# A change to a kernel

A Trainium2 kernel in raw Bass. Each change is traced through the code before it is run; then its result is given, and at the end why.

## The inputs

From the reference program:

~~~python
D_MODEL = 1024
BATCH = 1
SEQ = 256
DEPTH = 2
GRID_W = 64
CTX_LEN = 256
HEAD_DIM = 64
Q_BLOCK = 128
D_FF = 2816
N_MOD = 9
ROPE_BASE = 10000.0
EPS = 1e-6
NEG = -1e30
A_HEADS = 8
A_KV_HEADS = 2
A_WINDOW = 128
B_HEADS = 4
B_V_DIM = 2 * HEAD_DIM
C_HEADS = 8
C_Q_RANK = 768
C_KV_RANK = 256
C_NOPE = 64
C_ROPE = 32
C_V = 64
D_HEADS = 8
D_WIN_ROWS = 8
D_WIN_COLS = 16
N_EVEN = (DEPTH + 1) // 2
N_ODD = DEPTH // 2
AB_SPLITS = (A_HEADS * HEAD_DIM, B_HEADS * 2 * HEAD_DIM, A_KV_HEADS * HEAD_DIM, A_KV_HEADS * HEAD_DIM, B_HEADS * 2 * HEAD_DIM, B_HEADS * B_V_DIM)
AB_Q_WIDTH = AB_SPLITS[0] + AB_SPLITS[1]
AB_IN = sum(AB_SPLITS)
AB_OUT = A_HEADS * HEAD_DIM + B_HEADS * B_V_DIM
CD_SPLITS = (C_Q_RANK, D_HEADS * HEAD_DIM, C_KV_RANK + C_ROPE, D_HEADS * HEAD_DIM, D_HEADS * HEAD_DIM)
CD_Q_WIDTH = CD_SPLITS[0] + CD_SPLITS[1]
CD_IN = sum(CD_SPLITS)
CD_OUT = C_HEADS * C_V + D_HEADS * HEAD_DIM
NORM_EPS = 1e-6
D_FF_2 = 2752
A_HEADS_2 = 6
A_WIDTH = 384
def setup_inputs(seed=0):
    out = dict(first_inputs(seed))
    for name, value in second_inputs(seed + 1).items():
        if name != "x":
            out[name + "_2"] = value
    return out
def setup_inputs(seed=0):
    import zlib
    import numpy as np
    out = dict(_drawn_inputs(seed))
    spreads = {}
    factors = {'a_q_norm': 8.0,
     'a_k_norm': 8.0,
     'a_sink': 8.0,
     'b_q_norm': 4.565,
     'b_k_norm': 4.424,
     'b_lambda_q1': 6.615,
     'b_lambda_k1': 8.0,
     'b_lambda_q2': 5.075,
     'b_lambda_k2': 7.941,
     'c_q_a_norm': 8.0,
     'c_kv_a_norm': 5.801,
     'c_q_nope_norm': 8.0,
     'c_q_rope_norm': 8.0,
     'c_k_nope_norm': 8.0,
     'c_k_rope_norm': 8.0,
     'd_q_norm': 8.0,
     'd_k_norm': 8.0,
     'd_rpb': 3.79,
     'ffn1_norm_2': 2.958,
     'rwkv_k_k_2': 7.21,
     'rwkv_k_a_2': 4.365,
     'rwkv_ln_w_2': 5.464,
     'rwkv_ln_b_2': 8.0,
     'rwkv_vres_mu_2': 11.185,
     'rwkv_v0_2': 16.687,
     'dsa_kv_norm_2': 6.484,
     'ffn2_norm_2': 4.386,
     'final_norm_2': 7.886}
    for name, (base, spread) in spreads.items():
        noise = np.random.default_rng([zlib.crc32(name.encode()), seed]).standard_normal(out[name].shape)
        drawn = base * np.exp(spread * noise) if base else spread * noise
        out[name] = jnp.asarray(drawn.astype(out[name].dtype))
    for name, factor in factors.items():
        out[name] = (out[name] * factor).astype(out[name].dtype)
    return out
~~~

## The kernel

This version passes the check below. Parts that the changes do not touch are left out, as marked.

~~~python
from contextlib import ExitStack, contextmanager
import numpy as np
import concourse.bass as bass
from concourse import mybir
F32 = mybir.dt.float32
ALU = mybir.AluOpType
ACT = mybir.ActivationFunctionType
AX = mybir.AxisListType
P = 128
D = 1024
KD = D // P
T = 256
TC = 512
CH = 256
CHUNK = KD * CH
WEIGHT_SLOTS = 4
N_MOD = 9
# ... lines 18 to 23 stand in the diff
NEG = -1e30
TAKEN = -3e38
# ... lines 26 to 34 left out
LORA, MV = 9, 25
# ... lines 36 to 38 left out
def param_layout():
# ... lines 40 to 47 left out
    out, at = {}, 0
    for n, w in widths:
# ... lines 50 to 55 stand in the diff
SHARED2 = [("cosr", T), ("sinr", T), ("retm", 4 * 384), ("prodm", 512), ("levelm", LEVELS * 128), ("scanm", 768),
           ("causal", 2 * T)]
class Hand:
    def __init__(self, eng, plan):
        self.eng, self.plan = eng, plan
        self.wait_ge = eng.wait_ge
        self.seen, self.per = {}, {}
        self.turn, self.stages, self.per_turn = None, 0, {}
        self.job = {"A": 0, "V": 0, "chunk": 0, "split": 0}
    def next(self, sem, n=1):
        self.seen[sem] = self.seen.get(sem, 0) + n
        return self.seen[sem] if self.turn is None or not self.per.get(sem) else self.turn * self.per[sem] + self.seen[sem]
    @contextmanager
    def repeat(self, turns, jobs, per=None):
        per = per or {}
        before = dict(self.seen)
        with self.eng.Fori(0, turns) as i:
            self.turn, self.per, self.per_turn = i, per, jobs
            yield i
        for sem, n in self.seen.items():
            assert n - before.get(sem, 0) == per.get(sem, 0), (sem, n - before.get(sem, 0))
        self.turn = None
        for sem, n in per.items():
            self.seen[sem] += n * (turns - 1)
        for kind, n in jobs.items():
            self.job[kind] += n * (turns - 1)
    def take(self, pool):
        self.job[pool] += 1
        return self.job[pool] - 1
    def _turns(self, value, kind="A"):
        return value if self.turn is None else self.turn * (self.per_turn[kind] // 4) + value
    def opens(self, job):
        return self._turns(job // 4 + 1)
    def fills(self, job):
        return self._turns(job // 4 + 1)
    def frees(self, job):
        return self._turns(job // 4 + 2)
    def lands(self, chunk):
        value = 16 * (chunk // WEIGHT_SLOTS + 1)
        return value if self.turn is None else self.turn * (4 * self.per_turn["chunk"]) + value
    def splits(self, chunk):
        return self._turns(chunk // WEIGHT_SLOTS + 2, "chunk")
    def uses(self, split):
        return split if self.turn is None else self.turn * self.per_turn["split"] + split
# ... lines 100 to 105 left out
def build(nc, A, stop=None):
# ... lines 107 to 109 left out
    with ctx:
        def sb(name, shape):
            return ctx.enter_context(nc.sbuf_tensor(name, shape, F32))
        def sem(name):
            return ctx.enter_context(nc.semaphore(name))
# ... lines 115 to 118 left out
        bmod = sb("bmod", [P, 2, 144])
        cT = sb("cT", [P, KD, 32])
# ... lines 121 to 132 left out
        h_lo = over("h_lo", arena_at, [P, KD, TC])
# ... lines 134 to 137 left out
        banks = {p: [ctx.enter_context(nc.psum_tensor(f"bank{p}{b}", [P, 512], F32)) for b in range(4)] for p in "AV"}
        full = {p: [sem(f"full_{p}{b}") for b in range(4)] for p in "AV"}
        freed = {p: [sem(f"freed_{p}{b}") for b in range(4)] for p in "AV"}
        landed = [sem(f"chunk_landed{s}") for s in range(WEIGHT_SLOTS)]
        used = [sem(f"chunk_used{s}") for s in range(WEIGHT_SLOTS)]
        s_par, s_x, s_tab, s_tab2 = sem("params_in"), sem("x_in"), sem("tables1_in"), sem("tables2_in")
        s_bias, s_biasroom, s_room = sem("biases_in"), sem("biases_room"), sem("tables2_room")
        s_out, s_vdone = sem("out_stored"), sem("out_ready")
        v_self, a_self, pe_self = sem("vector_step"), sem("scalar_step"), sem("tensor_step")
        v_pe, a_pe = sem("vector_made_operand"), sem("scalar_made_operand")
        v_a, a_v = sem("vector_made_for_scalar"), sem("scalar_made_for_vector")
        v_g, g_pe = sem("vector_made_for_pool"), sem("pool_made_operand")
        mod_turn = sem("modulation_turn")
        x_made, h_made = sem("x_tiles_made"), sem("h_tile_made")
        head_summed = sem("index_head_summed")
        split_used, hi_made = sem("split_used"), sem("leading_part_made")
        plan = {"writer": None}
        def par(name, i=0, n=1, rows=slice(0, P)):
            at = PK[name][0] + i
            return pk[rows, at:at + n]
        cat = {}
# ... lines 159 to 177 left out
        squares, _ = room(0, KD, TC)
        silb, _end = room(20480, 4, TC)
        hid32, _end = room(_end, 2, TC)
        rsum, _ = room(22528, TC)
        assert _end <= 24064
        cond_rows, _ = room(0, 4, CH)
        side_mods, _ = room(24064, 4 * N_MOD * 4)
        side_rows, _ = room(24064 + 4 * N_MOD * 4, 2, CH)
        def groups(n):
            return [(0, 0)] if n == T else [(0, 0), (1, T)]
        def pe_norm(pe, n):
            pe.stage()
            j = pe.take("V")
            pe.wait_ge(freed["V"][j % 4], pe.opens(j))
            bank = banks["V"][j % 4]
            stream.let_go()
            for k in range(KD):
                if k % 2 == 0:
# ... lines 196 to 214 stand in the diff
                out = silb[:, k % 4, :] if split else hT[:, k, :]
                if affine:
                    for g, o in groups(n):
                        ins = act.eng.activation(out[:, o:o + T], out[:, o:o + T], ACT.Identity,
                                                 bias=mods[:, 8 * (affine - 1) + k, g:g + 1],
                                                 scale=mods[:, 8 * affine + k, g:g + 1])
                if split:
                    if affine:
                        ins.then_inc(a_self, 1)
                        act.wait_ge(a_self, act.next(a_self))
                    act.eng.activation(h_hi[:, k, 0:n], out[:, 0:n], ACT.Copy).then_inc(a_v, 1)
                else:
                    ins.then_inc(h_made, 1)
        def act_first(act, S, i):
            c, sp = plan[S["name"]]["chunk"] + i, plan[S["name"]]["split"] + i
# ... lines 230 to 251 left out
        def pe_split(pe, S, chunk, out, cols, tokens, rows=False, first=False):
# ... lines 253 to 266 left out
        def pe_split_tile(pe, S, chunk, c, w, n, first=False):
            j = pe.take("A")
            pe.wait_ge(freed["A"][j % 4], pe.opens(j))
            pe_split(pe, S, chunk, banks["A"][j % 4][0:w, 0:n], slice(c, c + w), slice(0, n),
                     first=first).then_inc(full["A"][j % 4], 1)
        def pe_split_rows(pe, S, chunk, c, w, n):
            for tt in range(n // P):
                j = pe.take("A")
                pe.wait_ge(freed["A"][j % 4], pe.opens(j))
                pe_split(pe, S, chunk, banks["A"][j % 4][:, 0:w], slice(c, c + w), slice(tt * P, tt * P + P),
                         rows=True).then_inc(full["A"][j % 4], 1)
        def act_hi(act, ahead):
            c, sp = act.job["chunk"] + ahead, act.job["split"] + ahead
            act.wait_ge(landed[c % WEIGHT_SLOTS], act.lands(c))
            if sp:
                act.wait_ge(split_used, act.uses(sp))
            act.eng.activation(w_hi[:, sp % 2, :], ring[:, c % WEIGHT_SLOTS, :], ACT.Copy).then_inc(hi_made, 1)
        def vec_lo(v, ahead):
            c, sp = v.job["chunk"] + ahead, v.job["split"] + ahead
            v.wait_ge(hi_made, v.next(hi_made))
            v.eng.tensor_tensor(w_lo[:, sp % 2, :], ring[:, c % WEIGHT_SLOTS, :], w_hi[:, sp % 2, :].bitcast(F32),
                                ALU.subtract).then_inc(used[c % WEIGHT_SLOTS], 1)
        def act_root(act, job, out, over, eps):
            act.wait_ge(full["V"][job % 4], act.fills(job))
            bank = banks["V"][job % 4]
# ... lines 292 to 300 stand in the diff
            v.wait_ge(v_self, v.next(v_self))
            for k in range(KD + 2 * bool(split)):
                if k < KD:
                    out = silb[:, k % 4, 0:n] if split else hT[:, k, 0:n]
                    if affine:
                        ins = v.eng.tensor_tensor(out, xT[:, k, 0:n], rsum[:, 0:n], ALU.mult)
                    else:
                        ins = v.eng.scalar_tensor_tensor(out, xT[:, k, 0:n], par(gain, k), rsum[:, 0:n], ALU.mult, ALU.mult)
                    if affine or split:
                        ins.then_inc(v_self, 1)
                        v.wait_ge(v_self, v.next(v_self))
                        v.eng.sem_inc(v_a, 1)
                    elif gain != "final":
                        ins.then_inc(h_made, 1)
                if split and k >= 2:
                    v.wait_ge(a_v, v.next(a_v))
                    v.eng.tensor_tensor(split["h_lo"][:, k - 2, 0:n], silb[:, (k - 2) % 4, 0:n], h_hi[:, k - 2, 0:n].bitcast(F32),
                                        ALU.subtract).then_inc(h_made, 1)
            if gain == "final":
                ins.then_inc(s_vdone, 1)
        class Stream:
            def __init__(self):
                self.pending, self.held = None, None
            def next(self, pe):
                c = pe.job["chunk"]
                pe.job["chunk"] += 1
                pe.wait_ge(landed[c % WEIGHT_SLOTS], pe.lands(c))
                self.pending, self.held = self.held, c % WEIGHT_SLOTS
                return ring[:, c % WEIGHT_SLOTS, :]
            def mm(self, pe, out, lhsT, rhs, start, stop):
                ins = pe.eng.matmul(out, lhsT, rhs, start=start, stop=stop)
                if self.pending is not None:
                    ins.then_inc(used[self.pending], 1)
                    self.pending = None
                return ins
            def let_go(self):
                self.pending, self.held = self.held, None
        stream = Stream()
        def by_k(chunk, kt=KD, w=CH):
            return chunk[:, 0:kt * w].rearrange("p (k c) -> p k c", k=kt)
        def segment(cols):
            out = []
            for c in range(0, cols, CH):
                tiles = [(q, min(P, cols - c - q)) for q in range(0, min(CH, cols - c), P)]
# ... lines 345 to 352 stand in the diff
                hi, lo = w
                a, b = rhs
                pairs = ((lo, a), (hi, b), (hi, a))
                for q, (l, r) in enumerate(pairs):
                    ins = pe.eng.matmul(out, l[wc], r, start=start and q == 0, stop=stop and q == 2)
                    if first and q == 0:
                        ins.then_inc(split_used, 1)
                return ins
            def run(cols):
# ... lines 362 to 368 stand in the diff
                    if kind == "down":
                        if jobs is None:
                            jobs = []
                            for p in "AAAAVVVV":
                                j = pe.take(p)
                                pe.wait_ge(freed[p][j % 4], pe.opens(j))
                                jobs.append((p, j))
                            hidden_at = 0
                        pe.wait_ge(v_pe, pe.next(v_pe))
                    pe.wait_ge(used[c % WEIGHT_SLOTS], pe.splits(c))
                    if kind == "down":
                        w = [m[:, b, :].rearrange("p (r c) -> p r c", r=2) for m in (w_hi, w_lo)]
                        for q, (_, rows) in enumerate(tiles):
# ... lines 382 to 391 left out
                    w = [m[:, b, :].rearrange("p (k c) -> p k c", k=KD) for m in (w_hi, w_lo)]
                    p = "A" if kind == "gate" else "V"
                    for q, (col, width) in enumerate(tiles):
                        j = pe.take(p)
                        pe.wait_ge(freed[p][j % 4], pe.opens(j))
                        for k in range(KD):
                            if i == 0 and q == 0:
                                pe.wait_ge(h_made, h_tiles[k])
# ... lines 400 to 415 stand in the diff
                        for _, w in tiles:
                            j = act.take("A")
                            act.wait_ge(full["A"][j % 4], act.fills(j))
                            act.eng.activation(silb[0:w, j % 4, 0:n], banks["A"][j % 4][0:w, 0:n],
                                               ACT.Silu).then_inc(freed["A"][j % 4], 1)
                    if kind == "up":
                        for q, (_, w) in enumerate(tiles):
                            act.wait_ge(v_a, act.next(v_a))
# ... lines 424 to 446 stand in the diff
                                            ALU.mult).then_inc(freed["V"][jv % 4], 1)
                        v.wait_ge(freed["V"][jv % 4], v.frees(jv))
                        v.eng.sem_inc(v_a, 1)
                    for q, (_, w) in enumerate(tiles):
                        v.wait_ge(a_v, v.next(a_v))
                        v.eng.tensor_tensor(hid_lo[0:w, at, 0:n], hid32[0:w, q, 0:n], hid_hi[0:w, at, 0:n].bitcast(F32),
                                            ALU.subtract).then_inc(v_self, 1)
                        v.wait_ge(v_self, v.next(v_self))
# ... lines 455 to 461 stand in the diff
            for c, (p, j) in enumerate(jobs):
                v.wait_ge(full[p][j % 4], v.fills(j))
                bank = banks[p][j % 4]
                for g, o in groups(n):
                    s = 0.5 if m is None else 1.0 if m == "one" else mods[:, 8 * m + c, g:g + 1]
                    ins = v.eng.scalar_tensor_tensor(xT[:, c, o:o + T], bank[:, o:o + T], s, xT[:, c, o:o + T],
                                                     ALU.mult, ALU.add)
                ins.then_inc(freed[p][j % 4], 1)
                v.wait_ge(freed[p][j % 4], v.frees(j))
                if last and c % 2:
                    v.eng.sem_inc(x_made, 1)
        def pe_tiles(pe, chunk, kt, plan_, rhs_of, first=False):
            for q, (c, w, n) in enumerate(plan_):
                j = pe.take("A")
                pe.wait_ge(freed["A"][j % 4], pe.opens(j))
# ... lines 477 to 490 left out
        def act_out(act, dst, rows=slice(0, P), width=None, func=ACT.Copy, bias=None, scale=1.0, skip=0):
# ... lines 492 to 494 left out
            src = bank[rows, skip:width]
            if len(dst.shape) == 3:
                src = src.rearrange("p (a b) -> p a b", a=dst.shape[1])
# ... lines 498 to 516 left out
                    for q in range(len(it["tiles"])):
                        ins = pe.eng.matmul(bank[:, 0:it["n"]], ones[it["size"]], sq[i % 2][:, q * it["n"]:(q + 1) * it["n"]],
                                            start=q == 0, stop=q == len(it["tiles"]) - 1)
# ... lines 520 to 522 left out
                for tile in it["tiles"]:
# ... lines 524 to 535 left out
                    rot[i - 1] = [base + q for q in range(len(items[i - 1]["tiles"]))]
                    base += len(items[i - 1]["tiles"])
            return norm, rot, base
        def act_heads(act, items, sq, rt):
            act.stage()
            norm, _, _ = heads_jobs(items, act.job["V"])
# ... lines 542 to 549 left out
                for q, tile in enumerate(items[i]["tiles"]):
# ... lines 551 to 559 left out
        def vec_heads(v, items, rt, inv_t, rot_t):
            v.stage()
            norm, rot, end = heads_jobs(items, v.job["V"])
# ... lines 563 to 570 left out
                    for q, tile in enumerate(it["tiles"]):
# ... lines 572 to 576 left out
                        elif q == len(it["tiles"]) - 1:
# ... lines 578 to 580 left out
                    for _ in it["tiles"]:
                        v.eng.sem_inc(v_pe, 1)
            def rotate(i):
                it = items[i]
                n = it["n"]
                for q, tile in enumerate(it["tiles"]):
                    v.wait_ge(full["V"][rot[i][q] % 4], v.fills(rot[i][q]))
                    bank = banks["V"][rot[i][q] % 4]
                    _, cos, sin = it["rot"]
                    v.eng.tensor_tensor(rot_t[:, 0:n], bank[:, 0:n], cat[sin][:, 0:n], ALU.mult).then_inc(freed["V"][rot[i][q] % 4], 1)
# ... lines 591 to 602 left out
        def item(tiles, n, size, over=None, gains=None, rot=None):
            return {"tiles": tiles, "n": n, "size": size, "over": over or size, "gains": gains, "rot": rot}
# ... lines 605 to 628 left out
        def pe_att(pe, gs, W, side=0):
            pe.stage()
            us = flat(gs)
            for st in att_steps(gs, side):
                u = st["front"]
                if u is not None:
                    for parts in us[u][2]["maps"]:
                        j = pe.take("V")
                        pe.wait_ge(freed["V"][j % 4], pe.opens(j))
                        bank = banks["V"][j % 4]
                        for i, (q, k) in enumerate(parts):
# ... lines 640 to 652 stand in the diff
                    j = pe.take("A")
                    pe.wait_ge(freed["A"][j % 4], pe.opens(j))
                    bank = banks["A"][j % 4]
                    pe.wait_ge(v_pe, pe.next(v_pe))
# ... lines 657 to 659 left out
                if st["group"] is not None:
                    g = st["group"]
                    pe.wait_ge(freed["A"][turned % 4], pe.frees(turned))
                    jo = pe.take("A")
                    pe.wait_ge(freed["A"][jo % 4], pe.opens(jo))
# ... lines 665 to 667 left out
                    for c, val in enumerate(gs[g]["vals"]):
                        ins = pe.eng.matmul(bank[r, 0:n], val, W["pT"][:, g % 2, c, 0:n], start=c == 0,
                                            stop=c == len(gs[g]["vals"]) - 1)
                    ins.then_inc(full["A"][jo % 4], 1)
# ... lines 672 to 684 stand in the diff
            act.stage()
            us = flat(gs)
            jobs, end = att_jobs(gs, act.job["A"], side)
            scores = act.job["V"]
            for st in att_steps(gs, side):
                u = st["front"]
                if st["rows"] is not None:
                    c, j = st["rows"], jobs["rows", st["rows"]]
                    act.job["chunk"] += 1
                    act.wait_ge(full["A"][j % 4], act.fills(j))
                    act.eng.activation(side_rows[:, c % 2, :], banks["A"][j % 4][:, 0:CH], ACT.Copy).then_inc(freed["A"][j % 4], 1)
# ... lines 696 to 733 left out
        def vec_att(v, gs, W, side=0):
            v.stage()
            us = flat(gs)
            jobs, end = att_jobs(gs, v.job["A"], side)
            v.job["chunk"] += side
            for u in range(len(us) + DEEP - 1):
# ... lines 740 to 765 left out
                if done >= 0:
# ... lines 767 to 771 left out
                    st = W["st"]
# ... lines 773 to 847 left out
        bias1, _ = room(16000, 16, T)
# ... lines 849 to 902 left out
        gate, s1 = room(s1, 3, T)
# ... lines 904 to 920 left out
        U, _ = room(s3 - 2 * 12 * P, 384)
        SA, _ = room(s3 - 2 * 12 * P + 384, 384)
        S, _ = room(s3 - 2 * 12 * P + 768, 2, 192)
# ... lines 924 to 949 left out
        def pe_mod(pe):
            pe.stage()
            stream.let_go()
            pe.wait_ge(a_pe, pe.next(a_pe))
            jm = pe.take("V")
# ... lines 955 to 961 stand in the diff
                    j = pe.take("A")
                    pe.wait_ge(freed["A"][j % 4], pe.opens(j))
                    for k in range(KD):
                        g = slice(32 * (k % 4), 32 * (k % 4) + 32)
# ... lines 966 to 969 left out
                for c, j in enumerate(jobs):
                    pe.wait_ge(freed["A"][j % 4], pe.frees(j))
                    for t in range(2):
                        ins = stream.mm(pe, banks["V"][jm % 4][:, bass.ds(i * 16 + 4 * c + 2 * t, 2)],
                                        cond_rows[:, c, t * P:(t + 1) * P], cat["sel"], True, True)
                ins.then_inc(mod_turn, 1)
# ... lines 976 to 982 stand in the diff
                    act.wait_ge(full["A"][j % 4], act.fills(j))
                    act.eng.activation(cond_rows[:, c, :], banks["A"][j % 4][:, 0:CH], ACT.Copy).then_inc(freed["A"][j % 4], 1)
# ... lines 985 to 1000 stand in the diff
            pe.stage()
            for c in range(KD):
                if c % 2 == 0:
                    w = by_k(stream.next(pe))
                p = "A" if c < 4 else "V"
                j = pe.take(p)
                pe.wait_ge(freed[p][j % 4], pe.opens(j))
# ... lines 1008 to 1033 left out
        def act_mix0(act):
            act.stage()
            items = rope_items0()
            norm, _, _ = heads_jobs(items, act.job["V"])
# ... lines 1038 to 1099 left out
        def act_mix1(act):
            act.stage()
            items = items1a()
            norm, _, _ = heads_jobs(items, act.job["V"])
# ... lines 1104 to 1451 left out
        def vec_mix2(v, l):
# ... lines 1453 to 1485 left out
                E.tensor_scalar(w2[:, t, :], bank[:, 0:T], 1e-24, None, ALU.max).then_inc(freed["V"][j % 4], 1)
# ... lines 1487 to 1540 left out
                E.tensor_tensor(k_[:, t, :], bank[:, 0:T], v_[:, t, :], ALU.mult).then_inc(freed["V"][j % 4], 1)
# ... lines 1542 to 1557 left out
            for lev in range(LEVELS):
# ... lines 1559 to 1570 left out
                for m in ([Xh, XTh] if lev < LEVELS - 1 else [XTh]):
                    for q in range(3):
# ... lines 1573 to 1575 left out
                        dst = m[:, 2 * q:2 * q + 2, :]
                        E.tensor_tensor(dst, dst, bank[:, :].rearrange("p (a b) -> p a b", a=2), ALU.add).then_inc(freed["V"][j % 4], 1)
# ... lines 1578 to 1592 left out
                    E.tensor_copy(dst[o, :], bank[o, 0:384]).then_inc(freed["V"][j % 4], 1)
# ... lines 1594 to 1602 left out
                    E.tensor_tensor(S1, bank[:, 0:192], S[:, ci % 2, :], ALU.add).then_inc(freed["V"][j % 4], 1)
# ... lines 1604 to 1617 left out
                E.scalar_tensor_tensor(yr[:, t, :], bank[:, 0:T], -1.0 / 64, yr[:, t, :], ALU.mult, ALU.add).then_inc(freed["V"][j % 4], 1)
# ... lines 1619 to 1662 left out
        def _(eng):
            pe = Hand(eng, plan)
            plan["writer"] = pe
            for p in "AV":
                for b in range(4):
                    eng.sem_inc(freed[p][b], 1)
            eng.wait_ge(s_par, 16 * 4)
            pe.wait_ge(v_pe, pe.next(v_pe))
            j = pe.take("V")
            pe.wait_ge(freed["V"][j % 4], pe.opens(j))
            bank = banks["V"][j % 4]
# ... lines 1674 to 1686 stand in the diff
                pe_norm(pe, TC)
                pe_mix0(pe)
            ffn("f0b", TC, F1)
            ffn("f1a", TC, F1)
# ... lines 1691 to 1705 left out
        def _(eng):
            act = Hand(eng, plan)
            for dst, src in ((pk, "pack"), (const, "const"), (bmod, "bmod"), (cT, "cT")):
                eng.dma_start(dst[:], A[src]).then_inc(s_par, 16)
            eng.dma_start(xT[:], A["xT"]).then_inc(s_x, 16)
            eng.dma_start(shared[:, 0:sum(w for _, w in SHARED)], A["tab1"]).then_inc(s_tab, 16)
            eng.wait_ge(s_par, 16 * 4)
            act.wait_ge(v_a, act.next(v_a))
            eng.activation(small[:, 5:7], small[:, 5:7], ACT.Exp).then_inc(a_v, 1)
            eng.activation(cT[:], cT[:], ACT.Silu).then_inc(a_self, 1)
            act.wait_ge(a_self, act.next(a_self))
# ... lines 1717 to 1728 stand in the diff
                act.stage()
            ffn("f0b", TC, F1, 7)
            ffn("f1a", TC, F1, 1)
# ... lines 1732 to 1746 left out
        def _(eng):
# ... lines 1748 to 1751 left out
            v.eng.tensor_tensor(small[:, 3:4], lam[:, 2:3], lam[:, 3:4], ALU.mult).then_inc(v_pe, 1)
            eng.tensor_scalar(small[:, 4:5], par("sub"), 1.0 - LAM_INIT, None, ALU.mult)
            j = v.take("V")
            v.wait_ge(full["V"][j % 4], v.fills(j))
            bank = banks["V"][j % 4]
            eng.tensor_copy(small[:, 5:7], bank[:, 0:2]).then_inc(freed["V"][j % 4], 1)
            v.wait_ge(freed["V"][j % 4], v.frees(j))
            eng.sem_inc(v_a, 1)
            v.wait_ge(a_v, v.next(a_v))
            eng.tensor_tensor(small[:, 7:8], small[:, 5:6], small[:, 6:7], ALU.subtract).then_inc(v_self, 1)
            v.wait_ge(v_self, v.next(v_self))
# ... lines 1763 to 1783 stand in the diff
                eng.sem_inc(s_biasroom, 1)
                vec_mix1(v)
                eng.sem_inc(s_room, 1)
            ffn("f1b", T, F1, 7, None, 8)
            if on("g0a"):
                eng.wait_ge(s_tab2, 16)
            for l in range(2):
# ... lines 1791 to 1794 left out
                ffn(f"g{l}b", T, F2, None, f"n2_{l}", None)
            if on("end"):
                vec_norm(v, T, None, "final")
        @block.gpsimd
        def _(eng):
            g = Hand(eng, plan)
            if on("mix0"):
                pool_rest(g, SPLIT0, 9)
            if on("mix1"):
                eng.wait_ge(s_biasroom, 1)
                eng.dma_start(bias1, A["bias"]).then_inc(s_bias, 16)
# ... lines 1806 to 1808 left out
            for l in range(2):
                if on(f"mix{2 + l}"):
                    pool_rest(g, SPLIT2[l], 14)
                    first = plan[f"mix{2 + l}"] + 30 + (12 if l else 9) + 6
                    g.wait_ge(v_g, g.next(v_g))
                    for lev in range(LEVELS):
                        if lev:
                            g.wait_ge(full["A"][(first + 3 * lev - 1) % 4], g.fills(first + 3 * lev - 1))
# ... lines 1817 to 1821 left out
        def _(eng):
# ... lines 1823 to 1847 left out
def _columns(chunks, w, width=CH):
    kt = w.shape[0] // P
    for c in range(0, w.shape[1], width):
        part = w[:, c:c + width]
        out = np.zeros((P, kt, width), np.float32)
        out[:, :, :part.shape[1]] = part.reshape(kt, P, -1).transpose(1, 0, 2)
        flat = np.zeros((P, CHUNK), np.float32)
        flat[:, :kt * width] = out.reshape(P, -1)
        chunks.append(flat)
def _rows(chunks, w):
    for r in range(0, w.shape[0], CH):
        out = np.zeros((2, P, D), np.float32)
# ... lines 1860 to 1870 stand in the diff
    heads = np.arange(512).reshape(8, 64)
# ... lines 1872 to 1878 stand in the diff
            pairs = np.concatenate([np.concatenate([heads[h], heads[h + 4]]) for h in range(4)])
            _columns(ch, np.concatenate([aq[:, pairs], bq, ak, bk, av, bv], axis=1))
            _columns(ch, I["w_mod"][1])
# ... lines 1882 to 1922 left out
    for n, value in (("one", 1.0), ("eps", EPS), ("gn_eps", GN_EPS)):
# ... lines 1924 to 1962 left out
def _tables():
# ... lines 1964 to 1966 left out
    first = np.concatenate([am, *_axial(16), *_axial(8)], axis=1).astype(f32)
# ... lines 1968 to 1996 left out
    I = {n: np.asarray(a) for n, a in inputs.items()}
    first, second = _tables()
# ... lines 1999 to 2010 left out
    A = {n: nc.dram_tensor(f"in_{n}", a.shape, F32, kind="ExternalInput").ap() for n, a in arrays.items()}
# ... lines 2012 to 2016 left out
~~~

## The check

Each version is built for the chip and then run in the instruction-level simulator with its race detector on. The run must end, and the outputs must be finite and agree with the reference within bounds. A version can fail by a data race, a semaphore race, a deadlock, NaN or inf, wrong values, a read of memory that it has not written, or a refusal by the build. The simulator fills memory that was never written with NaN and refuses most reads of bytes that still belong to an earlier tile.

## Change 1, to the kernel above

~~~diff
--- before.py
+++ after.py
@@ -18,6 +18,9 @@
 F1, F2 = 2816, 2752
 SEG = 1024
 SEG_TURNS = 2
+BESIDE = 8
+MOD_FIRST = 3
+MOD_CH = D // CH
 FR = mybir.dt.float32r
 EPS = 1e-6
 GN_EPS = 64e-5
@@ -50,6 +53,9 @@
         out[n] = (at, w)
         at += w
     return out, at
+def beside(cols):
+    n = 2 * -(-cols // CH)
+    return [1 + (0 < q <= BESIDE - n) for q in range(n)]
 CONST = [("ident", 128), ("ones128", 128), ("ones64", 128), ("ones32", 128), ("rot32", 128), ("rot16", 128),
          ("rot8", 128), ("sel", 2)]
 SHARED = [("amask", 512), ("cosh", TC), ("sinh", TC), ("cosm", TC), ("sinm", TC)]
@@ -196,19 +202,20 @@
                     pe.wait_ge(a_pe, pe.next(a_pe))
                 ins = stream.mm(pe, bank[:, 0:n], ones[128], squares[:, k, 0:n], k == 0, k == KD - 1)
             ins.then_inc(full["V"][j % 4], 1)
-        FFN = {"h_lo": h_lo}
+        FFN = {"h_lo": h_lo, "ahead": 0}
+        FFN_SIDE = {"h_lo": h_lo, "ahead": 1}
         SPLIT0 = {"name": "split0", "hi": w_hi, "h_lo": over("mix0_h_lo", arena_at + 4 * 16384, [P, KD, TC]),
                   "lo": [over("mix0_w_lo0", arena_at + 4 * (ARENA - CHUNK), [P, CHUNK]),
                          over("mix0_w_lo1", arena_at + 4 * 20480, [P, CHUNK])]}
         def act_norm(act, n, affine, split=None):
             act.stage()
-            if split is FFN:
-                act_hi(act, 0)
+            if split in (FFN, FFN_SIDE):
+                act_hi(act, split["ahead"])
             for k in range(0, KD, 2):
                 act.wait_ge(x_made, act.next(x_made))
                 act.eng.activation(squares[:, k:k + 2, 0:n], xT[:, k:k + 2, 0:n], ACT.Square).then_inc(a_pe, 1)
             act_root(act, act.take("V"), rsum[:, 0:n], D, par("eps"))
-            if split and split is not FFN:
+            if split and split not in (FFN, FFN_SIDE):
                 act_first(act, split, 0)
             for k in range(KD if affine or split else 0):
                 act.wait_ge(v_a, act.next(v_a))
@@ -292,9 +299,9 @@
             act.eng.activation(out, bank[:, 0:out.shape[1]], ACT.Sqrt, bias=eps, scale=1.0 / over).then_inc(freed["V"][job % 4], 1)
         def vec_norm(v, n, affine=None, gain=None, split=None):
             v.stage()
-            if split is FFN:
+            if split in (FFN, FFN_SIDE):
                 v.seen[hi_made] = v.job["split"]
-                vec_lo(v, 0)
+                vec_lo(v, split["ahead"])
             j = v.take("V")
             v.wait_ge(freed["V"][j % 4], v.frees(j))
             v.eng.reciprocal(rsum[:, 0:n], rsum[:, 0:n]).then_inc(v_self, 1)
@@ -345,8 +352,28 @@
                 out += [("gate", tiles), ("up", tiles)]
             return out + [("down", [(q, min(P, cols - c - q)) for q in range(0, min(CH, cols - c), P)])
                           for c in range(0, cols, CH)]
-        PER_SEG = {"A": 12, "V": 12, "chunk": 12, "split": 12}
-        def pe_ffn(pe, n, f):
+        def per_segment(side):
+            return {"A": 12 + 2 * BESIDE * side, "V": 12, "chunk": 12 + BESIDE * side, "split": 12}
+        def sides(cols, side):
+            return (beside(cols) if side else []) + [0] * 12
+        def pe_side_rows(pe):
+            w = by_k(stream.next(pe))
+            j = pe.take("A")
+            pe.wait_ge(freed["A"][j % 4], pe.opens(j))
+            for k in range(KD):
+                g = slice(32 * (k % 4), 32 * (k % 4) + 32)
+                ins = stream.mm(pe, banks["A"][j % 4][g, 0:CH], cT[:, k, :], w[:, k, :], k < 4, k >= 4)
+            ins.then_inc(full["A"][j % 4], 1)
+            return j
+        def pe_side_sums(pe, rows, i):
+            pe.wait_ge(freed["A"][rows % 4], pe.frees(rows))
+            j = pe.take("A")
+            pe.wait_ge(freed["A"][j % 4], pe.opens(j))
+            for t in range(2):
+                ins = stream.mm(pe, banks["A"][j % 4][:, 2 * t:2 * t + 2], side_rows[:, i % 2, t * P:(t + 1) * P],
+                                cat["sel"], True, True)
+            ins.then_inc(full["A"][j % 4], 1)
+        def pe_ffn(pe, n, f, side=False):
             pe.stage()
             h_tiles = [pe.next(h_made) for _ in range(KD)]
             def products(out, w, wc, rhs, start, stop, first):
@@ -362,7 +389,14 @@
                 hidden_at = 0
                 jobs = None
                 chunks = segment(cols)
+                waiting, turned = [], 0
                 for i, (kind, tiles) in enumerate(chunks):
+                    for q, rows in enumerate(waiting):
+                        if q == 0:
+                            stream.let_go()
+                        pe_side_sums(pe, rows, turned)
+                        turned += 1
+                    waiting = [pe_side_rows(pe) for _ in range(sides(cols, side)[i])]
                     c, b = pe.job["chunk"], pe.job["split"] % 2
                     pe.job["chunk"] += 1
                     pe.job["split"] += 1
@@ -400,16 +434,32 @@
                             ins = products(banks[p][j % 4][0:width, 0:n], w, (slice(0, P), k, slice(col, col + width)),
                                            [m[:, k, 0:n] for m in (h_hi, h_lo)], k == 0, k == KD - 1, q == 0 and k == 0)
                         ins.then_inc(full[p][j % 4], 1)
-            with pe.repeat(SEG_TURNS, PER_SEG, {v_pe: 4}):
+            with pe.repeat(SEG_TURNS, per_segment(side), {v_pe: 4}):
                 run(SEG)
             run(f - SEG_TURNS * SEG)
-        def act_ffn(act, n, f):
+        def act_ffn(act, n, f, side=False):
             act.stage()
             def run(cols, end):
                 at, chunks = 0, segment(cols)
+                b = sides(cols, side)
+                rows, turned = 0, 0
                 for i, (kind, tiles) in enumerate(chunks):
+                    for _ in range(b[i - 1] if i else 0):
+                        j = act.take("A")
+                        act.wait_ge(full["A"][j % 4], act.fills(j))
+                        at_ = 4 * (MOD_FIRST * MOD_CH + turned)
+                        dst = side_mods[:, at_ + 4 * BESIDE * SEG_TURNS:at_ + 4 * BESIDE * SEG_TURNS + 4] if act.turn is None else \
+                            side_mods[:, bass.ds(act.turn * (4 * BESIDE) + at_, 4)]
+                        act.eng.activation(dst, banks["A"][j % 4][:, 0:4], ACT.Copy).then_inc(freed["A"][j % 4], 1)
+                        turned += 1
+                    for _ in range(b[i]):
+                        j = act.take("A")
+                        act.wait_ge(full["A"][j % 4], act.fills(j))
+                        act.eng.activation(side_rows[:, rows % 2, :], banks["A"][j % 4][:, 0:CH], ACT.Copy).then_inc(freed["A"][j % 4], 1)
+                        rows += 1
+                    act.job["chunk"] += b[i]
                     if not end or i < len(chunks) - 1:
-                        act_hi(act, 1)
+                        act_hi(act, 1 + (b[i + 1] if i < len(chunks) - 1 else b[0]))
                     act.job["chunk"] += 1
                     act.job["split"] += 1
                     if kind == "gate":
@@ -424,23 +474,27 @@
                             act.eng.activation(hid_hi[0:w, at, 0:n], hid32[0:w, q, 0:n], ACT.Copy).then_inc(a_v, 1)
                             at += 1
                 act.job["A"] += 4
-            with act.repeat(SEG_TURNS, PER_SEG, {v_a: 8}):
+            with act.repeat(SEG_TURNS, per_segment(side), {v_a: 8}):
                 run(SEG, False)
             run(f - SEG_TURNS * SEG, True)
-        def vec_ffn(v, n, f, m):
+        def vec_ffn(v, n, f, m, side=False):
             v.stage()
             def run(cols, end):
                 at, chunks = 0, segment(cols)
-                a0 = v.job["A"]
+                b = sides(cols, side)
                 for i, (kind, tiles) in enumerate(chunks):
+                    v.job["chunk"] += b[i]
+                    v.job["A"] += b[i] + (b[i - 1] if i else 0)
                     if not end or i < len(chunks) - 1:
-                        vec_lo(v, 1)
+                        vec_lo(v, 1 + (b[i + 1] if i < len(chunks) - 1 else b[0]))
                     v.job["chunk"] += 1
                     v.job["split"] += 1
+                    if kind == "gate":
+                        gates = [v.take("A") for _ in tiles]
                     if kind != "up":
                         continue
                     for q, (_, w) in enumerate(tiles):
-                        jv, ja = v.take("V"), v.take("A")
+                        jv, ja = v.take("V"), gates[q]
                         v.wait_ge(freed["A"][ja % 4], v.frees(ja))
                         v.wait_ge(full["V"][jv % 4], v.fills(jv))
                         v.eng.tensor_tensor(hid32[0:w, q, 0:n], silb[0:w, ja % 4, 0:n], banks["V"][jv % 4][0:w, 0:n],
@@ -455,7 +509,7 @@
                         at += 1
                     v.eng.sem_inc(v_pe, 1)
                 add_to_x(v, [("A", v.take("A")) for _ in range(4)] + [("V", v.take("V")) for _ in range(4)], n, m, end)
-            with v.repeat(SEG_TURNS, PER_SEG, {hi_made: 12, a_v: 8, v_self: 8}):
+            with v.repeat(SEG_TURNS, per_segment(side), {hi_made: 12, a_v: 8, v_self: 8}):
                 run(SEG, False)
             run(f - SEG_TURNS * SEG, True)
         def add_to_x(v, jobs, n, m, last):
@@ -640,13 +694,7 @@
                             ins = pe.eng.matmul(bank[:, 0:us[u][2]["nk"]], q, k, start=i == 0, stop=i == len(parts) - 1)
                         ins.then_inc(full["V"][j % 4], 1)
                 if st["rows"] is not None:
-                    w = by_k(stream.next(pe))
-                    jr = pe.take("A")
-                    pe.wait_ge(freed["A"][jr % 4], pe.opens(jr))
-                    for k in range(KD):
-                        g = slice(32 * (k % 4), 32 * (k % 4) + 32)
-                        ins = stream.mm(pe, banks["A"][jr % 4][g, 0:CH], cT[:, k, :], w[:, k, :], k < 4, k >= 4)
-                    ins.then_inc(full["A"][jr % 4], 1)
+                    jr = pe_side_rows(pe)
                 if st["turned"] is not None:
                     u = st["turned"]
                     un = us[u][2]
@@ -672,13 +720,7 @@
                 if st["turned"] is not None:
                     turned = j
                 if st["sums"] is not None:
-                    pe.wait_ge(freed["A"][rows % 4], pe.frees(rows))
-                    js = pe.take("A")
-                    pe.wait_ge(freed["A"][js % 4], pe.opens(js))
-                    for t in range(2):
-                        ins = pe.eng.matmul(banks["A"][js % 4][:, 2 * t:2 * t + 2], side_rows[:, st["sums"] % 2, t * P:(t + 1) * P],
-                                            cat["sel"], start=True, stop=True)
-                    ins.then_inc(full["A"][js % 4], 1)
+                    pe_side_sums(pe, rows, st["sums"])
                 if st["rows"] is not None:
                     rows = jr
         def act_att(act, gs, W, side=0):
@@ -955,7 +997,7 @@
             pe.wait_ge(freed["V"][jm % 4], pe.opens(jm))
             if stream.pending is not None:
                 stream.mm(pe, banks["V"][jm % 4][0:32, 0:32], cT[:, 0, :], cT[:, 0, :], True, True)
-            with pe.repeat(9, {"A": 4, "chunk": 4}) as i:
+            with pe.repeat(MOD_FIRST, {"A": 4, "chunk": 4}) as i:
                 jobs = []
                 for c in range(4):
                     w = by_k(stream.next(pe))
@@ -976,7 +1018,7 @@
             pe.eng.sem_inc(full["V"][jm % 4], 1)
         def act_mod(act):
             act.stage()
-            with act.repeat(9, {"A": 4, "chunk": 4}):
+            with act.repeat(MOD_FIRST, {"A": 4, "chunk": 4}):
                 for c in range(4):
                     j = act.take("A")
                     act.job["chunk"] += 1
@@ -985,16 +1027,18 @@
         def vec_mod(v):
             v.stage()
             j = v.take("V")
-            v.wait_ge(mod_turn, v.next(mod_turn, N_MOD))
-            vec_mods(v, 0, banks["V"][j % 4][:, 0:144])
+            v.wait_ge(mod_turn, v.next(mod_turn, MOD_FIRST))
+            vec_mods(v, 0, banks["V"][j % 4], 0, MOD_FIRST)
             v.eng.sem_inc(freed["V"][j % 4], 1)
-        def vec_mods(v, l, src):
+        def vec_mods(v, l, src, first, end):
             m2 = mods[:, :, :].rearrange("p a b -> p (a b)")
-            v.eng.tensor_tensor(m2, src, bmod[:, l, :], ALU.add).then_inc(v_self, 1)
+            r = slice(16 * first, 16 * end)
+            v.eng.tensor_tensor(m2[:, r], src[:, r], bmod[:, l, r], ALU.add).then_inc(v_self, 1)
             v.wait_ge(v_self, v.next(v_self))
             for m, add, mul in ((1, 1.0, 1.0), (4, 1.0, 1.0), (7, 1.0, 1.0), (2, 0.0, 0.5), (8, 0.0, 0.5)):
-                seg = m2[:, 16 * m:16 * m + 16]
-                ins = v.eng.tensor_scalar(seg, seg, add, mul, ALU.add, ALU.mult)
+                if first <= m < end:
+                    seg = m2[:, 16 * m:16 * m + 16]
+                    ins = v.eng.tensor_scalar(seg, seg, add, mul, ALU.add, ALU.mult)
             ins.then_inc(v_self, 1)
             v.wait_ge(v_self, v.next(v_self))
         def pe_out(pe, n, rhs_of):
@@ -1674,13 +1718,13 @@
             eng.matmul(bank[:, 0:2], ones[128], small[:, 2:4], start=True, stop=True).then_inc(full["V"][j % 4], 1)
             def splits_from(pe, name):
                 plan[name] = {"chunk": pe.job["chunk"], "split": pe.job["split"], "h": pe.seen[h_made] + KD}
-            def ffn(name, n, f):
+            def ffn(name, n, f, side=False):
                 if on(name):
                     pe_norm(pe, n)
-                    pe_ffn(pe, n, f)
+                    pe_ffn(pe, n, f, side)
             if on("mod0"):
                 pe_mod(pe)
-            ffn("f0a", TC, F1)
+            ffn("f0a", TC, F1, True)
             if on("mix0"):
                 eng.wait_ge(s_tab, 16)
                 splits_from(pe, "split0")
@@ -1717,12 +1761,12 @@
             if on("mod0"):
                 eng.sem_inc(a_pe, 1)
                 act_mod(act)
-            def ffn(name, n, f, m):
+            def ffn(name, n, f, m, side=False):
                 if on(name):
-                    act_norm(act, n, m, split=FFN)
-                    act_ffn(act, n, f)
+                    act_norm(act, n, m, split=FFN_SIDE if side else FFN)
+                    act_ffn(act, n, f, side)
             eng.wait_ge(s_x, 16)
-            ffn("f0a", TC, F1, 1)
+            ffn("f0a", TC, F1, 1, True)
             if on("mix0"):
                 act_norm(act, TC, 4, SPLIT0)
                 act_mix0(act)
@@ -1763,21 +1807,24 @@
             eng.tensor_scalar(small[:, 1:2], small[:, 7:8], LAM_INIT, -1.0, ALU.add, ALU.mult).then_inc(v_self, 1)
             v.wait_ge(v_self, v.next(v_self))
             eng.wait_ge(s_x, 16)
-            def ffn(name, n, f, affine, gain, m):
+            def ffn(name, n, f, affine, gain, m, side=False):
                 if on(name):
-                    vec_norm(v, n, affine, gain, split=FFN)
-                    vec_ffn(v, n, f, m)
+                    vec_norm(v, n, affine, gain, split=FFN_SIDE if side else FFN)
+                    vec_ffn(v, n, f, m, side)
             if on("mod0"):
                 vec_mod(v)
             eng.sem_inc(x_made, KD // 2)
-            ffn("f0a", TC, F1, 1, None, 2)
+            ffn("f0a", TC, F1, 1, None, 2, True)
             if on("mix0"):
                 eng.wait_ge(s_tab, 16)
+                j = v.job["A"] - 5
+                v.wait_ge(freed["A"][j % 4], v.frees(j))
+                vec_mods(v, 0, side_mods, MOD_FIRST, N_MOD)
                 vec_norm(v, TC, 4, split=SPLIT0)
                 vec_mix0(v)
             ffn("f0b", TC, F1, 7, None, 8)
             if on("mod1"):
-                vec_mods(v, 1, side_mods)
+                vec_mods(v, 1, side_mods, 0, N_MOD)
             ffn("f1a", TC, F1, 1, None, 2)
             if on("mix1"):
                 vec_norm(v, TC, 4)
@@ -1860,11 +1907,15 @@
         part = w[r:r + CH]
         out.reshape(-1, D)[:part.shape[0]] = part
         chunks.append(out.transpose(1, 0, 2).reshape(P, -1))
-def _ffn(chunks, g, u, d):
+def _ffn(chunks, g, u, d, side=None):
     for s in range(0, g.shape[1], SEG):
-        for c in range(s, min(s + SEG, g.shape[1]), CH):
-            _columns(chunks, g[:, c:c + CH])
-            _columns(chunks, u[:, c:c + CH])
+        n = min(SEG, g.shape[1] - s)
+        before = beside(n) if side else []
+        for q, c in enumerate(range(s, s + n, CH)):
+            for i, w in enumerate((g, u)):
+                for _ in range(before[2 * q + i] if side else 0):
+                    chunks.append(side.pop(0))
+                _columns(chunks, w[:, c:c + CH])
         _rows(chunks, d[s:s + SEG])
 def _stream(I):
     ch = []
@@ -1872,7 +1923,9 @@
     for l in range(2):
         if l == 0:
             _columns(ch, I["w_mod"][0])
-        _ffn(ch, I["ffn1_w_gate"][l], I["ffn1_w_up"][l], I["ffn1_w_down"][l])
+            side = ch[MOD_FIRST * MOD_CH:]
+            del ch[MOD_FIRST * MOD_CH:]
+        _ffn(ch, I["ffn1_w_gate"][l], I["ffn1_w_up"][l], I["ffn1_w_down"][l], None if l else side)
         if l == 0:
             w = I["ab_w_in"][0]
             aq, bq, ak, av, bk, bv = np.split(w, np.cumsum([512, 512, 128, 128, 512]), axis=1)
~~~

### Trace

1. The hunks, in order.
- Constants `BESIDE = 8`, `MOD_FIRST = 3`, `MOD_CH = 4`, and `beside(cols)`.
- `FFN["ahead"] = 0`, `FFN_SIDE["ahead"] = 1`. `act_norm` and `vec_norm` pass `split["ahead"]` to `act_hi` and `vec_lo` (`w_hi`, `w_lo`, `ring`, `hi_made`, `split_used`, `used`).
- `per_segment`, `sides`, `pe_side_rows` and `pe_side_sums` (A banks, `side_rows`, stream bookkeeping).
- `pe_ffn`, `act_ffn`, `vec_ffn`: side chunks between split chunks, new look-ahead `1 + b[...]`, gate jobs kept in `gates`, `side_mods` written.
- `pe_att` uses the helpers.
- `pe_mod`, `act_mod`, `vec_mod`: 3 turns instead of 9. `vec_mods` works on a range.
- Calls: `f0a` with side, `vec_mods(v, 0, side_mods, 3, 9)` before mix0's norm.
- Host packing `_ffn`, `_stream`.

2. Chunk counts. `beside(1024)`: n = 8, so eight entries of 1, sum 8. Last segment, 2816 - 2048 = 768 columns: n = 6, entries [1, 2, 2, 1, 1, 1], sum 8. Three segments take 24 chunks, and 36 - 12 = 24 remain after `del ch[MOD_FIRST * MOD_CH:]`. The host pops side chunks before each gate or up chunk by the same list. Order and number match.

3. Loop strides. Per turn of a 1024 segment: A = 8 gate + 4 down + 16 side = 28, V = 12, chunks 20, splits 12. 28 and 20 divide by 4, so bank and slot indices are the same on each turn. `lands` advances 80 = 16 * 5 per turn. Vector's body adds 16 side, 8 from `gates` and 4 in `add_to_x`, also 28. Closed.

4. A job order, last segment, base 0. PE: row 0, gates 1 and 2; sum 3, rows 4 and 5; sums 6 and 7, rows 8 and 9, gates 10 and 11; sums 12 and 13, row 14. ScalarE's loops follow the same order: sums of `b[i - 1]`, rows of `b[i]`, gate. `silb[:, j % 4]` may now meet an earlier gate's slot, but the ACT "up" step waits `v_a` for both tiles first, and Vector raises it only after its product is complete. Closed.

5. Release of side chunks. In `Stream.next`, `self.pending, self.held = self.held, ...`; a second row chunk's first matmul raises `used` for the first, and `let_go` before the sums lets the first sum matmul raise it for the last. The Trainium skill's TensorE page says matmuls start and complete in program order, so the slot's reads are over by then. Closed.

6. Could the ring block with b = 2? At i = 0 of the last segment the split chunk is 1 and ACT wants chunk 4, in slot 0 of chunk 0. Chunk 0 is released by sum job 3, which needs row 0's free, raised before ACT's `act_hi`, and job -1's free by `add_to_x`. At i = 1 chunk 7 needs chunk 3, released by sum job 6, which needs job 2 freed earlier. No cycle in the chunk dimension.

7. The split dimension of the same look-ahead. The line is `c, sp = act.job["chunk"] + ahead, act.job["split"] + ahead`. It is printed and no hunk alters it; `vec_lo` has the same line. So `ahead` moves the split number as well as the chunk number. Does a side chunk count as a split? No: `per_segment` gives `"split": 12`, and `pe.job["split"] += 1` comes once per gate, up or down chunk. Which split does the first call name?

8. First call, `f0a`. After three turns `act.job["chunk"]` = 12 and `act.job["split"]` = 0, since modulation makes no split. `act_norm(..., split=FFN_SIDE)` starts with `act_hi(act, split["ahead"])`, ahead = 1. Then c = 13, the right first gate chunk, but sp = 1 where PE uses `b = pe.job["split"] % 2` = 0. The condition `if sp:` is now true, so ACT executes `act.wait_ge(split_used, act.uses(sp))`, that is `split_used >= 1`. In the passing code ahead = 0 gave sp = 0 and no wait.

9. Who can raise `split_used` to 1? In `products`, `if first and q == 0: ins.then_inc(split_used, 1)`, on the first product of a split chunk. For `f0a` that is behind `pe_norm`, and there `pe.wait_ge(a_pe, pe.next(a_pe))` needs the Square activations. Those are issued on ACT after `act_hi`, behind the blocked wait. The product also waits `h_made` for a normalised tile, which ACT writes later in the same function. `pe_split` belongs to mix0 and later, after `f0a` on PE.

10. Might the semaphore begin at 1? Some lines are left out. The printed protocol speaks against it: `uses` returns `split` itself, and for sp = 1 in the old code the value 1 means split 0's first product has completed. A seed would let sp = 2 pass at 2 after only split 0's first product, while split 0 is still read from slot 0. `if sp:` exists because split 0 has no earlier increment. The printed PE seeding loop raises only `freed[p][b]`. The wait therefore has no supplier.

11. The cycle: ACT waits for PE's first split product; PE waits for ACT's squares. Vector first runs `v.wait_ge(hi_made, v.next(hi_made))` in `vec_lo`, whose increment is on the ACT copy after the blocked wait, so Vector stops too. No schedule avoids it, because each wait stands in program order on its queue.

12. What would follow without the block? `w_hi[:, 1, :]` would hold the first weights while PE reads `w_hi[:, 0, :]`. At i = 0, ahead = 1 + 1 gives sp = 2, waiting for `split_used >= 2` before split 1 exists: a second circular wait. Both come later than step 11.

13. `vec_mods` over ranges. First call: columns 0:48 of the V bank, written by three turns of 16, with m = 1 and 2. Second: 48:144 of `side_mods`. ACT writes 48 + 4 * turned, plus 32 per turn, with +64 in the last segment, ending at 144. m = 4, 7 and 8 are adjusted. `v.job["A"] - 5` is the last sum job, just before four down jobs. The indices close.

14. `SPLIT0`'s `mix0_w_lo0` begins at `ARENA - CHUNK`; `ARENA` and the pool's waits are left out, so whether it covers `side_mods` is not decided. It lies after `f0a` in any case.

15. Build side. `split in (FFN, FFN_SIDE)` compares dicts of different length for `SPLIT0`, so no element comparison arises. The dynamic `bass.ds` output has the form `pe_mod` already uses. The `repeat` assertions hold: `hi_made` 12, `a_v` 8, `v_self` 8, `v_a` 8, `v_pe` 4. No refusal for shape or space is visible.

16. Ranking. The first and certain fault is `split_used >= 1` at the head of `f0a`'s norm on ACT, caused by `ahead` shifting the split index with the chunk index. The wrong `w_hi` slots and the possible arena overlap lie behind it. The forecast is a hang in the first feed-forward part, with ACT, PE and Vector waiting on one another.

Verdict before the run: it deadlocks (chance of passing: 3 in 100).

### Result

The version deadlocked.

~~~text
DeadlockException: Deadlock detected!
simulate(): machine quiescent with 53 timeline(s) still parked — deadlock:
  core 0 I-15733: parked on SemWait { wait: SyncWait { sync_type: semaphore, id: 146, ant_name: Some("split_used"), wait_mode: sem_ge_imm, wait_value: Some(1), wait_reg: None }, receive_overhead_ns: 8 }
  core 0 I-197: parked on SemWait { wait: SyncWait { sync_type: semaphore, id: 137, ant_name: Some("scalar_made_operand"), wait_mode: sem_ge_imm, wait_value: Some(2), wait_reg: None }, receive_overhead_ns: 29 }
[cut]
~~~

## Trying a fix

Steps 7 to 11 found it: I-15733 is ScalarE's `split_used` >= 1, and I-197 is TensorE's `scalar_made_operand` >= 2 in `pe_norm`. Side chunks must shift only the chunk index. A related slip is mended: V-bank waits advance by `per_turn["A"] // 4`, now 7 instead of 3.

~~~diff
--- before.py
+++ after.py
@@ -91,10 +91,10 @@
     def _turns(self, value, kind="A"):
         return value if self.turn is None else self.turn * (self.per_turn[kind] // 4) + value
-    def opens(self, job):
-        return self._turns(job // 4 + 1)
-    def fills(self, job):
-        return self._turns(job // 4 + 1)
-    def frees(self, job):
-        return self._turns(job // 4 + 2)
+    def opens(self, job, pool="A"):
+        return self._turns(job // 4 + 1, pool)
+    def fills(self, job, pool="A"):
+        return self._turns(job // 4 + 1, pool)
+    def frees(self, job, pool="A"):
+        return self._turns(job // 4 + 2, pool)
     def lands(self, chunk):
         value = 16 * (chunk // WEIGHT_SLOTS + 1)
@@ -211,5 +211,5 @@
             act.stage()
             if split in (FFN, FFN_SIDE):
-                act_hi(act, split["ahead"])
+                act_hi(act, 0, split["ahead"])
             for k in range(0, KD, 2):
                 act.wait_ge(x_made, act.next(x_made))
@@ -283,12 +283,12 @@
                 pe_split(pe, S, chunk, banks["A"][j % 4][:, 0:w], slice(c, c + w), slice(tt * P, tt * P + P),
                          rows=True).then_inc(full["A"][j % 4], 1)
-        def act_hi(act, ahead):
-            c, sp = act.job["chunk"] + ahead, act.job["split"] + ahead
+        def act_hi(act, ahead, beside_=0):
+            c, sp = act.job["chunk"] + ahead + beside_, act.job["split"] + ahead
             act.wait_ge(landed[c % WEIGHT_SLOTS], act.lands(c))
             if sp:
                 act.wait_ge(split_used, act.uses(sp))
             act.eng.activation(w_hi[:, sp % 2, :], ring[:, c % WEIGHT_SLOTS, :], ACT.Copy).then_inc(hi_made, 1)
-        def vec_lo(v, ahead):
-            c, sp = v.job["chunk"] + ahead, v.job["split"] + ahead
+        def vec_lo(v, ahead, beside_=0):
+            c, sp = v.job["chunk"] + ahead + beside_, v.job["split"] + ahead
             v.wait_ge(hi_made, v.next(hi_made))
             v.eng.tensor_tensor(w_lo[:, sp % 2, :], ring[:, c % WEIGHT_SLOTS, :], w_hi[:, sp % 2, :].bitcast(F32),
@@ -302,5 +302,5 @@
             if split in (FFN, FFN_SIDE):
                 v.seen[hi_made] = v.job["split"]
-                vec_lo(v, split["ahead"])
+                vec_lo(v, 0, split["ahead"])
             j = v.take("V")
             v.wait_ge(freed["V"][j % 4], v.frees(j))
@@ -406,5 +406,5 @@
                             for p in "AAAAVVVV":
                                 j = pe.take(p)
-                                pe.wait_ge(freed[p][j % 4], pe.opens(j))
+                                pe.wait_ge(freed[p][j % 4], pe.opens(j, p))
                                 jobs.append((p, j))
                             hidden_at = 0
@@ -428,5 +428,5 @@
                     for q, (col, width) in enumerate(tiles):
                         j = pe.take(p)
-                        pe.wait_ge(freed[p][j % 4], pe.opens(j))
+                        pe.wait_ge(freed[p][j % 4], pe.opens(j, p))
                         for k in range(KD):
                             if i == 0 and q == 0:
@@ -460,5 +460,5 @@
                     act.job["chunk"] += b[i]
                     if not end or i < len(chunks) - 1:
-                        act_hi(act, 1 + (b[i + 1] if i < len(chunks) - 1 else b[0]))
+                        act_hi(act, 1, b[i + 1] if i < len(chunks) - 1 else b[0])
                     act.job["chunk"] += 1
                     act.job["split"] += 1
@@ -487,5 +487,5 @@
                     v.job["A"] += b[i] + (b[i - 1] if i else 0)
                     if not end or i < len(chunks) - 1:
-                        vec_lo(v, 1 + (b[i + 1] if i < len(chunks) - 1 else b[0]))
+                        vec_lo(v, 1, b[i + 1] if i < len(chunks) - 1 else b[0])
                     v.job["chunk"] += 1
                     v.job["split"] += 1
@@ -497,8 +497,8 @@
                         jv, ja = v.take("V"), gates[q]
                         v.wait_ge(freed["A"][ja % 4], v.frees(ja))
-                        v.wait_ge(full["V"][jv % 4], v.fills(jv))
+                        v.wait_ge(full["V"][jv % 4], v.fills(jv, "V"))
                         v.eng.tensor_tensor(hid32[0:w, q, 0:n], silb[0:w, ja % 4, 0:n], banks["V"][jv % 4][0:w, 0:n],
                                             ALU.mult).then_inc(freed["V"][jv % 4], 1)
-                        v.wait_ge(freed["V"][jv % 4], v.frees(jv))
+                        v.wait_ge(freed["V"][jv % 4], v.frees(jv, "V"))
                         v.eng.sem_inc(v_a, 1)
                     for q, (_, w) in enumerate(tiles):
@@ -515,5 +515,5 @@
         def add_to_x(v, jobs, n, m, last):
             for c, (p, j) in enumerate(jobs):
-                v.wait_ge(full[p][j % 4], v.fills(j))
+                v.wait_ge(full[p][j % 4], v.fills(j, p))
                 bank = banks[p][j % 4]
                 for g, o in groups(n):
@@ -522,5 +522,5 @@
                                                      ALU.mult, ALU.add)
                 ins.then_inc(freed[p][j % 4], 1)
-                v.wait_ge(freed[p][j % 4], v.frees(j))
+                v.wait_ge(freed[p][j % 4], v.frees(j, p))
                 if last and c % 2:
                     v.eng.sem_inc(x_made, 1)
~~~

The first call now names chunk 13 and split 0, so it waits for no product; later calls name the next split and skip the side chunks. V banks advance 3 counts a turn and A banks 7, matching 12 and 28 jobs. The remaining risk is `mix0_w_lo0`: the left-out value of `ARENA` may place it over `side_mods`, which Vector reads before the norm while Pool may already write. That keeps the chance moderate. Chance of passing: 66 in 100.

The patched version failed with a data race.

~~~text
RaceCondition: Single-core race (core 0)
WRITE(mix0_w_lo0_56) without proper synchronization with prior op READ(arena) which is DVE instruction #152, but this WRITE is only synchronized with DVE instructions through #151.
Prior Instruction I-20191 : DVE TensorTensor wait:S[freed_A1]>=24 out=[dt.float32@mods_set+48:[[144, 128], [1, 96]]] in=[dt.float32@arena_set+24112:[[25616, 128], [1, 96]], dt.float32@bmod_set+48:[[288, 128], [1, 96]]] op=AluOpType.add  update:S[vector_step]++1
Current Instruction I-26007 :  PL TensorTensor wait:S[leading_part_made]>=34 out=[dt.float32r@mix0_w_lo0_56_set:[[2048, 128], [1, 2048]]] in=[dt.float32@ring_set+2048:[[8192, 128], [1, 2048]], dt.float32@w_hi_53_set:[[4096, 128], [1, 2048]]] op=AluOpType.subtract  update:S[chunk_used1]++1
  F
~~~

### A second try, on top of the first

The first fault is gone: `f0a` has run, and a fault it hid shows. Vector's add I-20191 in the second `vec_mods` reads `side_mods` at 24064 + 48 = 24112. The arena row is 25616 wide, so `mix0_w_lo0` likely starts at 25616 - 2048 = 23568 and covers it. Pool's I-26007 writes there after `leading_part_made` >= 34. `F1` makes 12 + 12 + 9 = 33 copies, so the 34th comes from `act_first` in mix0's `act_norm`, ahead of its first `v_a` wait. ScalarE therefore promises nothing about Vector's read. The change put that read before mix0. ScalarE must wait for Vector's modulation before the norm, and Pool inherits that order through `hi_made`. One matched `v_a` pair leaves the other split norms untouched.

~~~diff
--- before.py
+++ after.py
@@ -1769,4 +1769,5 @@
             ffn("f0a", TC, F1, 1, True)
             if on("mix0"):
+                act.wait_ge(v_a, act.next(v_a))
                 act_norm(act, TC, 4, SPLIT0)
                 act_mix0(act)
@@ -1821,4 +1822,5 @@
                 v.wait_ge(freed["A"][j % 4], v.frees(j))
                 vec_mods(v, 0, side_mods, MOD_FIRST, N_MOD)
+                v.eng.sem_inc(v_a, 1)
                 vec_norm(v, TC, 4, split=SPLIT0)
                 vec_mix0(v)
~~~

`vec_mods` waits for its own steps, so the new increment follows the read, and Pool's write now follows it through ScalarE. No circle forms: Vector needs only ScalarE's last sum copy, TensorE's down products and the tables before it. Each side gains one `v_a` count outside any loop. What remains is a left-out line that depends on the old count, or another reader of the shared arena bytes. Chance of passing: 80 in 100.

The patched version passed the check.

The run confirms that the three mends suffice together for this check; it was not run on a chip, and the `pool` argument was tested by no run alone. The patch cures the race but orders more than needed: ScalarE's squares and root for mix0 now wait for Vector's tables and modulation, though a wait just before `act_first` would do. The second try's start of `mix0_w_lo0` and its reading of `act_first` rest partly on left-out lines.

## Why change 1 failed

Three rules decide the case, all from the code.

Each queue runs in order, so a wait whose only increment lies behind it never ends. One `ahead` served two counters as long as every streamed feed-forward chunk was also a split.

A threshold must grow per turn by what its own bank receives. `_turns(self, value, kind="A")` served both pools only while `PER_SEG` held A = V = 12.

Tensors that share arena bytes need a semaphore path from the last read to the next write when the two are on different engines. Before the change `side_mods` was read only after mix0, so the early write of `mix0_w_lo0` met no pending read of it.

A chip would hang on the first two, since the cycle and the missing counts are in the program; the Trainium skill's hang page names unsatisfiable waits as a cause. On the third it could give wrong modulations without an error: the skill's architecture page says engines run in parallel and synchronize only through semaphores.

The trace in hindsight. Steps 7 to 11 decided the first failure and hold.

Step 3 ends "Closed" wrongly. It found A = 28 and V = 12 but tested only bank and slot indices and the `lands` threshold, not the bank thresholds. By the code, turn 1 of the loop would have waited for V counts that never come. The first try mended this together with the split index, so no run shows it alone.

Step 16's list of later faults therefore lacks this one. Step 12's second circular wait is sound; the patched version lacks it.

Step 14 left open whether `mix0_w_lo0` covers `side_mods`, and set the question aside because the write lies after `f0a`. Step 13 had the other half: the second `vec_mods` reads `side_mods` after `f0a` too. The first try's run settled the overlap and showed that nothing ordered Pool's write after that read.

To carry over. When uncounted extra items are put into a stream that several counters shared, recompute every look-ahead and every per-turn threshold separately for each counter (chunk, split, A, V), including the first call where a guard such as `if sp:` skips a wait. When a read of shared arena bytes moves, find the next writer of those bytes on every engine and the semaphore path to it.
